# A change to a kernel

A Trainium2 kernel in raw Bass for eight cores. Each change is traced through the code before it is run; then its result is given, and at the end why.

## The inputs

From the reference program:

~~~python
D_MODEL = 2048
BATCH = 8
SEQ = 2048
DEPTH = 1
HEAD_DIM = 128
N_HEADS_SB = 8
N_HEADS_FOX = 8
D_SB = N_HEADS_SB * HEAD_DIM
D_FOX = N_HEADS_FOX * HEAD_DIM
D_FF = -(-8 * D_MODEL // (3 * 256)) * 256
Q_BLOCK = 128
RMS_EPS = 1e-6
SPLIT_SIZES = (D_SB, D_SB, D_SB, D_FOX, D_FOX, D_FOX, N_HEADS_FOX, D_MODEL, D_MODEL)
SPLIT_POINTS = (D_SB, 2 * D_SB, 3 * D_SB,
                3 * D_SB + D_FOX, 3 * D_SB + 2 * D_FOX, 3 * D_SB + 3 * D_FOX,
                3 * D_SB + 3 * D_FOX + N_HEADS_FOX,
                3 * D_SB + 3 * D_FOX + N_HEADS_FOX + D_MODEL)
D_IN = 3 * D_SB + 3 * D_FOX + N_HEADS_FOX + 2 * D_MODEL
kernel_name = "hybrid_stickbreak_forgetting_gated_block"
def setup_inputs(seed: int = 0) -> dict:
    key = jax.random.key(seed)
    ks = jax.random.split(key, 14)
    f32 = jnp.float32
    def dense(k, fan_in, fan_out):
        return jax.random.normal(k, (DEPTH, fan_in, fan_out), f32) * (fan_in ** -0.5)
    def gain(k):
        return 1.0 + 0.02 * jax.random.normal(k, (DEPTH, D_MODEL), f32)
    return {
        "x": jax.random.normal(ks[0], (BATCH, SEQ, D_MODEL), f32),
        "norm_mix_pre": gain(ks[1]),
        "norm_mix_post": gain(ks[2]),
        "w_in": dense(ks[3], D_MODEL, D_IN),
        "b_forget": 3.0 + 0.1 * jax.random.normal(ks[4], (DEPTH, N_HEADS_FOX), f32),
        "w_branch_sb": dense(ks[5], D_SB, D_MODEL),
        "w_branch_fox": dense(ks[6], D_FOX, D_MODEL),
        "w_out": dense(ks[7], D_MODEL, D_MODEL),
        "norm_ffn_pre": gain(ks[8]),
        "norm_ffn_post": gain(ks[9]),
        "w_ffn_gate": dense(ks[10], D_MODEL, D_FF),
        "w_ffn_up": dense(ks[11], D_MODEL, D_FF),
        "w_ffn_down": dense(ks[12], D_FF, D_MODEL),
    }
~~~

## The kernel

This version passes the check below. Parts that the changes do not touch are left out, as marked.

~~~python
import itertools
import numpy as np
import ml_dtypes
from contextlib import ExitStack
import concourse.bass as bass
import concourse.mybir as mybir
from concourse.bass_utils import run_bass_kernel_spmd
F32 = mybir.dt.float32
BF16 = mybir.dt.bfloat16
AF = mybir.ActivationFunctionType
ALU = mybir.AluOpType
D = 2048
S = 2048
NH = 8
DH = 128
DFF = 5632
DIN = 10248
KC = D // 128
FC = DFF // 128
NB = S // 128
NCH = S // 512
EPS = 1e-6
# ... lines 23 to 28 left out
class Res:
    __slots__ = ("name", "w", "rs")
    def __init__(self, name):
        self.name = name
        self.w = None
        self.rs = {}
# ... lines 35 to 39 left out
class Eng:
    def __init__(self, kb, name):
        self.kb = kb
# ... lines 43 to 48 left out
    def wait(self, ev):
# ... lines 50 to 52 left out
        self.prog.append(("w", sem, val))
        self.waited[sem] = val
    def tick(self):
        if self.count >= EPOCH:
            self.sem = self.kb.new_sem("e_" + self.name)
            self.own_sems.add(self.sem)
# ... lines 59 to 61 left out
    def replay(self, eng):
        for it in self.prog:
            if it[0] == "w":
                eng.wait_ge(it[1], it[2])
            else:
                _, calls, sem, inc = it
# ... lines 68 to 74 left out
class KB:
# ... lines 76 to 84 left out
    def new_sem(self, name):
        self.nsem += 1
        return self.stack.enter_context(self.nc.semaphore(f"{name}_{self.nsem}"))
# ... lines 88 to 110 left out
    def op(self, E, meth, kw, reads=(), writes=()):
        return self.group(E, [(meth, kw)], reads, writes)
    def group(self, E, calls, reads=(), writes=()):
        for ev in self._deps(reads, writes):
            if E is self.pe and ev[0] in E.own_sems:
                continue
            E.wait(ev)
        ev = E.tick()
        E.prog.append(("o", list(calls), ev[0], 1))
        self._commit(ev, reads, writes)
        return ev
    def dma(self, Q, ds, out, in_, reads=(), writes=(), gate=()):
        for r in gate:
            if r.w is not None:
                Q.wait(r.w)
        return self.dma_multi(Q, ds, [(out, in_)], reads, writes)
    def turn(self, Q, ds, out, in_, reads=(), writes=()):
        return self.dma_multi(Q, ds, [(out, in_)], reads, writes, "dma_start_transpose")
    def dma_multi(self, Q, ds, pairs, reads=(), writes=(), meth="dma_start"):
        for ev in self._deps(reads, writes):
            Q.wait(ev)
        Q.prog.append(("o", [(meth, dict(out=o, in_=i)) for o, i in pairs], ds.sem, 16))
        ds.count += 16 * len(pairs)
        ev = (ds.sem, ds.count)
        self._commit(ev, reads, writes)
        return ev
class Alloc:
# ... lines 138 to 149 left out
        for it in self.live:
# ... lines 151 to 153 left out
    def kill(self, res):
        keep = []
        for it in self.live:
            (self.dead if it[2] is res else keep).append(it)
        self.live = keep
# ... lines 159 to 177 left out
class Filler:
    def __init__(self, items, total):
        self.items = list(items)
        self.n = len(self.items)
        self.total = max(1.0, float(total))
        self.done = 0.0
        self.out = 0
    def tick(self, w=1.0):
        self.done += w
        want = min(self.n, int(self.n * self.done / self.total + 1e-6))
        while self.out < want:
            self.items[self.out]()
            self.out += 1
    def burst(self, k):
        while k > 0 and self.out < self.n:
            self.items[self.out]()
            self.out += 1
            k -= 1
    def flush(self):
        self.burst(self.n)
class Slot:
    def __init__(self, kb, name, shape, dtype, dma=False):
# ... lines 200 to 202 left out
        self.ds = kb.dsem(name) if dma else None
        self.kb = kb
# ... lines 205 to 207 left out
        kb = self.kb
        kb.al.n += 1
        return kb.nc.alloc_sbuf_tensor_at(f"{self.name}_v{kb.al.n}", shape, dtype, offset=self.off)
def build_nc(debug=None, upto=99):
    nc = bass.Bass("TRN2", target_bir_lowering=False)
    G = {}
    G["xT"] = nc.dram_tensor("xT", [D, S], F32, kind="ExternalInput").ap()
    G["xq"] = nc.dram_tensor("xq", [NCH, 128, KC, 512], F32, kind="ExternalInput").ap()
    G["wqkv_t"] = nc.dram_tensor("wqkv_t", [48, 128, KC, 128], F32, kind="ExternalInput").ap()
    G["wf_t"] = nc.dram_tensor("wf_t", [128, KC, 8], F32, kind="ExternalInput").ap()
    G["wg_t"] = nc.dram_tensor("wg_t", [32, 128, KC, 128], F32, kind="ExternalInput").ap()
    G["wb_t"] = nc.dram_tensor("wb_t", [KC, 128, 2 * NH, 128], F32, kind="ExternalInput").ap()
    G["wo_t"] = nc.dram_tensor("wo_t", [KC, 128, KC, 128], F32, kind="ExternalInput").ap()
    G["wgu_s"] = nc.dram_tensor("wgu_s", [FC // 2, 2, 128, 4096], F32, kind="ExternalInput").ap()
    G["wfd_t"] = nc.dram_tensor("wfd_t", [KC, 128, FC, 128], F32, kind="ExternalInput").ap()
    G["gains_d"] = nc.dram_tensor("gains", [128, 4 * KC], F32, kind="ExternalInput").ap()
    G["bf_d"] = nc.dram_tensor("bfg", [128, 128], F32, kind="ExternalInput").ap()
    G["cbf_d"] = nc.dram_tensor("cbf", [128, 4 * 128], BF16, kind="ExternalInput").ap()
    G["cf_d"] = nc.dram_tensor("cf32", [128, 2 * 128], F32, kind="ExternalInput").ap()
    G["outT"] = nc.dram_tensor("outT", [D, S], F32, kind="ExternalOutput").ap()
    G["OTs"] = nc.dram_tensor("OTs", [2 * NH, DH, S], BF16).ap()
    G["mixs"] = nc.dram_tensor("mixs", [D, S], F32).ap()
    G["hs"] = nc.dram_tensor("hs", [D, S], F32).ap()
    G["wob"] = nc.dram_tensor("wob", [KC, 128, KC, 128], BF16).ap()
    G["fd"] = nc.dram_tensor("fd", [12, 7, 128, 1024], BF16).ap()
    G["ad"] = nc.dram_tensor("ad", [FC, 128, S], BF16).ap()
    G["ffs"] = nc.dram_tensor("ffs", [D, S], F32).ap()
    G["dbg"] = None
    if debug is not None:
        G["dbg"] = {k: nc.dram_tensor("dbg_" + k, shp, dt, kind="ExternalOutput").ap()
                    for k, (shp, dt) in debug.items()}
    with ExitStack() as top:
        arena = top.enter_context(nc.sbuf_tensor("arena", [128, 212736], mybir.dt.uint8))
        kb = KB(nc, top)
        kb.al = Alloc(nc)
        banks = []
# ... lines 244 to 251 left out
        with nc.Block() as block:
            @block.sync
            def _(e):
                kb.sp.replay(e)
            @block.tensor
            def _(e):
                kb.pe.replay(e)
            @block.scalar
            def _(e):
                kb.act.replay(e)
            @block.vector
            def _(e):
                kb.dve.replay(e)
            @block.gpsimd
            def _(e):
                kb.pool.replay(e)
    return nc
def _emit(nc, kb, banks, pairs, G, upto):
    PE, ACT, DVE, POOL, SP = kb.pe, kb.act, kb.dve, kb.pool, kb.sp
    al = kb.al
# ... lines 272 to 276 left out
    OTs, mixs, hs, ffs, dbg = G["OTs"], G["mixs"], G["hs"], G["ffs"], G["dbg"]
    final_events = []
    cbf = Slot(kb, "cbf", [128, 4 * 128], BF16, dma=True)
    cf = Slot(kb, "cf", [128, 2 * 128], F32, dma=True)
    gains = Slot(kb, "gains", [128, 4 * KC], F32, dma=True)
# ... lines 282 to 286 left out
    ones_bf = cbf.t[:, 0:128]
# ... lines 288 to 292 left out
    TH = 1024
    rstd2 = Slot(kb, "rstd2", [128, TH], F32)
# ... lines 295 to 298 left out
    for r_ in uR:
# ... lines 300 to 302 left out
    def finish():
        last = {}
        for sem, val in final_events:
            last[sem] = max(val, last.get(sem, 0))
        for ev in last.items():
            SP.wait(ev)
    def rstd_from_banks(bank_ids, dst_t, dst_r, col0, tmp):
        for i, bi in enumerate(bank_ids):
            bt, br = banks[bi]
            sl = slice(col0 + i * 512, col0 + (i + 1) * 512)
            kb.op(DVE, "tensor_scalar", dict(out=tmp.t[:, 0:512], in0=bt[:, :], scalar1=1.0 / D, scalar2=EPS,
                                             op0=ALU.mult, op1=ALU.add), writes=[br, tmp.r])
            kb.op(ACT, "activation", dict(out=tmp.t[:, 0:512], in_=tmp.t[:, 0:512], func=AF.Ln), writes=[tmp.r])
            kb.op(ACT, "activation", dict(out=dst_t[:, sl], in_=tmp.t[:, 0:512], func=AF.Exp, scale=-0.5),
                  reads=[tmp.r], writes=[dst_r])
# ... lines 318 to 322 left out
    NW = 6
# ... lines 324 to 329 left out
    def take():
        b_ = ring[cnt["r"] % 3]
        cnt["r"] += 1
        return b_
    def ptake():
        b_ = pring[cnt["p"] % 2]
        cnt["p"] += 1
        return b_
    def load_w(upto_n, after=()):
        while cnt["w"] < min(len(wseq), upto_n):
# ... lines 340 to 342 left out
            dst = wbf[n % NW]
            kb.dma(POOL, dst.ds, dst.t[:, :, :], wqkv_t[kind * 24 + j * 8 + i], writes=[dst.r], gate=after)
    def mk_qkv(par):
        sets = []
# ... lines 347 to 357 left out
    def evict(E, dst_ap, dst_r, bank, scale=None):
        bt, br_ = bank
        if E is ACT:
            kw = dict(out=dst_ap, in_=bt, func=AF.Copy)
# ... lines 362 to 369 left out
    def proj_tile(n, tc, E):
        kind, i, j = wseq[n]
        w = wbf[n % NW]
        dst = qkv[i % 2][kind][j]
        st_ = {}
        def half(hf_):
            def f():
                if hf_ == 0:
                    st_["b"] = ptake()
                bt, br_ = st_["b"]
                ks = range(8 * hf_, 8 * hf_ + 8)
                kb.group(PE, [("matmul", dict(out=bt[:, :], lhsT=w.t[:, k, :],
                                              rhs=uT.t[:, k, tc * 512:(tc + 1) * 512],
                                              start=(k == 0), stop=(k == KC - 1))) for k in ks],
                         reads=[w.r, uR[tc]], writes=[br_])
                if hf_ == 1:
                    evict(E, dst.t[:, tc * 512:(tc + 1) * 512], dst.c[tc], (bt[:, :], br_), SCALE if j == 0 else None)
            return f
        def vhalf(hf_):
            def f():
                if hf_ == 0:
                    st_["b"] = ptake()
                bt, br_ = st_["b"]
                for a in (2 * hf_, 2 * hf_ + 1):
                    t0 = tc * 512 + a * 128
                    kb.group(PE, [("matmul", dict(out=bt[:, a * 128:(a + 1) * 128], lhsT=uT.t[:, k, t0:t0 + 128],
                                                  rhs=w.t[:, k, :], start=(k == 0), stop=(k == KC - 1)))
                                  for k in range(KC)],
                             reads=[w.r, uR[tc]], writes=[br_])
                if hf_ == 1:
                    evict(E, dst.t[:, 4 * tc:4 * tc + 4, 0:128], dst.c[tc], (bt.rearrange("p (a b) -> p a b", a=4), br_))
# ... lines 401 to 415 left out
    def norm_sq(tc, j):
        bt, br = banks[6 + tc % 2]
# ... lines 418 to 467 left out
    load_w(2, after=[xs[2].r])
    load_w(4, after=[xs[7].r])
# ... lines 470 to 482 left out
    load_w(6, after=[xs[1].r])
# ... lines 484 to 501 left out
    NKE, NWT = 6, 11
    Wb = [Slot(kb, f"W{i}", [128, 512], BF16) for i in range(4)]
    WT = [Slot(kb, f"WT{i}", [128, 4, 128], BF16, dma=True) for i in range(NWT)]
    be = [Slot(kb, f"be{i}", [128, 512], BF16) for i in range(NKE)]
# ... lines 506 to 514 left out
    for qb in range(NB):
        hi = (qb + 1) * 128
        n = hi
        while hi > 0:
            lo = max(0, hi - 512)
# ... lines 520 to 524 left out
    def sb_A(g, par, qb, n, lo, hi):
        qT, kT, V = qkv[par][0]
        w = hi - lo
        b_, k_, i_, w_, wt = be[g % NKE], ke[g % NKE], In[0], Wb[g % 4], WT[g % NWT]
# ... lines 529 to 534 left out
        kb.group(PE, calls, reads=[qT.c[qb // 4], cbf.r] + kT.c[lo // 512:(hi - 1) // 512 + 1], writes=[zr])
# ... lines 536 to 539 left out
    def sb_S(g, qb, n, lo, hi):
        w = hi - lo
        b_, k_, i_, w_, wt = be[g % NKE], ke[g % NKE], In[0], Wb[g % 4], WT[g % NWT]
# ... lines 543 to 549 left out
    def sb_B(g, hh, par, qb, n, lo, hi):
# ... lines 551 to 554 left out
        nb = (hi - lo) // 128
# ... lines 556 to 569 left out
    def acc(j):
        bt, br_ = banks[6 + j // 2]
# ... lines 572 to 581 left out
        kb.group(PE, calls, reads=[kT.c[b // 4], qT.c[c], cbf.r], writes=[rz])
# ... lines 583 to 596 left out
        kb.group(PE, calls, reads=[V.c[b // 4], p.r], writes=brs)
# ... lines 598 to 624 left out
    def tiles(ns, tcs, then=None):
        out = []
        for n in ns:
            kind, _, j = wseq[n]
# ... lines 629 to 652 left out
    def at(off, name, shape, dtype, dma=False):
        al.top = off
        end = off + int(np.prod(shape[1:])) * (2 if dtype == BF16 else 4)
        for o, e, r in al.live:
            assert not (o < end and off < e), (name, r.name)
        return Slot(kb, name, shape, dtype, dma=dma)
    def gate_tile(w, tc, bi):
        bt, br_ = banks[bi]
        def half(hf_):
            def f():
                kb.group(PE, [("matmul", dict(out=bt[:, :], lhsT=w.t[:, k, :], rhs=uT.t[:, k, tc * 512:(tc + 1) * 512],
                                              start=(k == 0), stop=(k == KC - 1)))
                              for k in range(8 * hf_, 8 * hf_ + 8)], reads=[w.r, uR[tc]], writes=[br_])
            return f
        return [half(0), half(1)]
    def load_A(c):
        for j, src in ((0, wg_t[c]), (1, wg_t[KC + c]), (2, wb_t[c])):
            dst = wg[c % 2][j]
# ... lines 671 to 676 left out
    for i in range(NH):
# ... lines 678 to 681 left out
        fl = Filler(items, 2 * 22)
        fl2 = Filler(late, 2 * 18)
        for t0 in range(0, NU, GR):
# ... lines 685 to 691 left out
            if i == NH - 1 and t0 in (12, 16, 20, 28):
                a_ = {12: 0, 16: 3, 20: 8, 28: 11}[t0]
# ... lines 694 to 729 left out
    for sl in [OT1] + wg[0] + wg[1]:
# ... lines 731 to 735 left out
    NQ = S // 512
    mix_res = [[Res(f"mix{c}_{q}") for q in range(NQ)] for c in range(KC)]
    h_res = [[Res(f"h{c}_{q}") for q in range(NQ)] for c in range(KC)]
    ff_res = [[Res(f"ff{c}_{q}") for q in range(NQ)] for c in range(KC)]
    a_res = [[Res(f"a{f}_{q}") for q in range(NQ)] for f in range(FC)]
    ad = G["ad"]
    wgu_s = G["wgu_s"]
# ... lines 743 to 745 left out
    def at(off_kb, name, shape, dtype, dma=False):
        return at_b(base + int(off_kb * 1024), name, shape, dtype, dma=dma)
    def drop(*slots):
        for s_ in slots:
            al.kill(s_.r)
    stores = {}
    def st2(sl, kind="p"):
        if (sl.name, kind) not in stores:
            stores[(sl.name, kind)] = kb.dsem("st_" + kind + sl.name)
        return stores[(sl.name, kind)]
    def stat_mm(bi, sq_ap, sq_res, c):
        sb_t, sb_r = banks[bi]
        kb.op(PE, "matmul", dict(out=sb_t[:, :], lhsT=ones_bf, rhs=sq_ap, start=(c == 0), stop=(c == KC - 1)),
              reads=[sq_res, cbf.r], writes=[sb_r])
# ... lines 760 to 765 left out
        for r_ in rr:
            al.register(merged.off, merged.off + KC * TH * 2, r_)
    WO = 156.75
    named = {}
    def sat(off, name, shape, dtype):
        sl = at(off, name, shape, dtype)
        if name not in named:
            named[name] = kb.dsem(name)
        sl.ds = named[name]
# ... lines 775 to 783 left out
        return (OT1, EARLY_H.index(hh)) if hh in EARLY_H else (OT2, LATE_H.index(hh))
    def load_OT(hf, tile):
        heads_ = EARLY_H if tile is OT1 else LATE_H
        for a_ in range(0, len(heads_), len(heads_) // 2):
# ... lines 788 to 791 left out
    nb = {"a": 0, "w": 0}
    def P5(hf, filler):
        for c in range(KC):
            wgs, wgf, wb = wg[c % 2]
            first = hf == 0 and c == 0
# ... lines 797 to 803 left out
            def gates(tc):
                q = 2 * hf + tc
                tsl = slice(q * 512, (q + 1) * 512)
# ... lines 807 to 847 left out
    def load_wo(c):
        dst = wo[nb["w"] % 3]
        nb["w"] += 1
        kb.dma(SP, dst.ds, dst.t[:, :, :], wob[c], reads=[wob_r], writes=[dst.r])
    def WOUT(hf, filler, bset):
        pend = []
# ... lines 854 to 856 left out
        for c in range(KC):
            w = wo[(w0 + c) % 3]
            parts = [range(0, 12), range(12, 16)] if c == 0 else [range(0, 16)]
            bb = [banks[bset[(n + tc) % len(bset)]] for tc in range(2)]
            for ks in parts:
                for tc in range(2):
                    bt, br_ = bb[tc]
# ... lines 864 to 869 left out
            for tc in range(2):
                bt, br_ = bb[tc]
# ... lines 872 to 885 left out
    def hpass_items(hf, sbank0, xh, mh, sqh):
        jobs = [(c, tc) for c in range(KC) for tc in range(2)]
        NJ = len(jobs)
# ... lines 889 to 892 left out
        def load(n):
            if n < NJ:
                c, tc, q, tsl = where(n)
# ... lines 896 to 898 left out
        def make(n):
            c, tc, q, tsl = where(n)
            xx, mm = xh[n % len(xh)], mh[n % len(mh)]
            kb.op(DVE, "scalar_tensor_tensor", dict(out=mm.t[:, :], in0=mm.t[:, :], scalar=gains.t[:, KC + c:KC + c + 1],
                                                    in1=rstdm.t[:, tc * 512:(tc + 1) * 512], op0=ALU.mult, op1=ALU.mult),
                  reads=[gains.r, rstdm.r], writes=[mm.r])
            kb.op(POOL, "tensor_tensor", dict(out=mm.t[:, :], in0=mm.t[:, :], in1=xx.t[:, :], op=ALU.add),
                  reads=[xx.r], writes=[mm.r])
            kb.dma(POOL, st2(mm), hs[c * 128:(c + 1) * 128, tsl], mm.t[:, :], reads=[mm.r], writes=[h_res[c][q]])
        def square(n):
            mm, qq = mh[n % len(mh)], sqh[n % len(sqh)]
            kb.op(ACT, "activation", dict(out=qq.t[:, :], in_=mm.t[:, :], func=AF.Square), reads=[mm.r], writes=[qq.r])
        def stat(n):
            c, tc, q, tsl = where(n)
            qq = sqh[n % len(sqh)]
            stat_mm(sbank0 + tc, qq.t[:, :], qq.r, c)
        def item(n):
            def f():
                if n == 0:
                    load(0)
                    load(1)
                load(n + 2)
                if n < NJ:
                    make(n)
                if 1 <= n <= NJ:
                    square(n - 1)
                if 3 <= n:
                    stat(n - 3)
            return f
        def fin():
            rstd_from_banks([sbank0, sbank0 + 1], rstd2.t, rstd2.r, 0, tmpH[0])
        return [item(n) for n in range(NJ + 3)] + [fin]
    tmpH = [tmpB]
    FORM_B = {1: 0, 5: 1, 2: 2, 3: 3, 4: 4, 6: 5, 7: 6}
    def u2_items(hf, Ft, FR, hb):
        def load(k):
            if k < 8:
                for i, sl in enumerate(hb[k % len(hb)]):
                    r = k + 8 * i
                    kb.dma(SP, sl.ds, sl.t[:, :], hs[r * 128:(r + 1) * 128, hf * TH:(hf + 1) * TH],
                           reads=[h_res[r][2 * hf], h_res[r][2 * hf + 1]], writes=[sl.r])
        def mk(k):
            def f():
                if len(hb) > 1:
                    load(k + 1)
                pr = hb[k % len(hb)]
                for i, sl in enumerate(pr):
                    r = k + 8 * i
                    kb.op(DVE, "scalar_tensor_tensor",
                          dict(out=sl.t[:, :], in0=sl.t[:, :], scalar=gains.t[:, 2 * KC + r:2 * KC + r + 1],
                               in1=rstd2.t[:, :], op0=ALU.mult, op1=ALU.mult),
                          reads=[gains.r, rstd2.r], writes=[sl.r])
                B11, B12 = pr[0].t[:, 0:512], pr[0].t[:, 512:1024]
                B21, B22 = pr[1].t[:, 0:512], pr[1].t[:, 512:1024]
                rr = [pr[0].r, pr[1].r]
                for p, a_, b_, op in ((1, B11, B22, ALU.add), (5, B22, None, None), (2, B11, None, None),
                                      (3, B12, B22, ALU.subtract), (4, B21, B11, ALU.subtract),
                                      (6, B11, B12, ALU.add), (7, B21, B22, ALU.add)):
                    dst = Ft.t[:, FORM_B[p], k, :]
                    if b_ is None:
                        kb.op(ACT, "activation", dict(out=dst, in_=a_, func=AF.Copy), reads=rr, writes=[FR[FORM_B[p]]])
                    else:
                        kb.op(DVE, "tensor_tensor", dict(out=dst, in0=a_, in1=b_, op=op), reads=rr,
                              writes=[FR[FORM_B[p]]])
                if len(hb) == 1:
                    load(k + 1)
            return f
        return [lambda: load(0)] + [mk(k) for k in range(8)]
    def mkF(off, name):
        Ft = at(off, name, [128, 7, 8, 512], BF16)
        FR = [Res(f"{name}_{p}") for p in range(7)]
        for i, r_ in enumerate(FR):
            al.register(Ft.off + 8192 * i, Ft.off + 8192 * (i + 1), r_)
        return Ft, FR
    nofill = Filler([], 1)
    N0 = 12
    FORM_A = {1: (0, 3, ALU.add), 5: (0, 1, ALU.add), 2: (2, 3, ALU.add), 3: (0, None, None), 4: (3, None, None),
# ... lines 976 to 1013 stand in the diff
    load_wo(0)
    load_wo(1)
    load_wo(2)
    load_OT(1, OT1)
    load_OT(1, OT2)
    WOUT(0, nofill, [0, 1, 2, 3])
    drop(*wo)
    xh = [sat(WO + 2 * i, f"xh{i}", [128, 512], F32) for i in range(4)]
    mh = [sat(WO + 8 + 2 * i, f"mh{i}", [128, 512], F32) for i in range(2)]
    mh += [sat(WO + 20 + 2 * i, f"mh{2 + i}", [128, 512], F32) for i in range(3)]
    sqh = [at(WO + 26 + i, f"sqh{i}", [128, 512], BF16) for i in range(3)]
    fl = Filler(hpass_items(0, 6, xh, mh, sqh), 28)
    P5(1, fl)
    fl.flush()
    drop(*xh, *mh, *sqh)
    wo = mk_wo()
    nb["w"] = 0
    load_wo(0)
    load_wo(1)
    load_wo(2)
    al.kill(uT.r)
    for r_ in uR:
        al.kill(r_)
    drop(OT1, OT2, *s1, *s2, m1, m2)
    for w_ in wg:
        drop(*w_)
    hb = [[at(108 + 8 * i + 4 * j, f"hb{i}{j}", [128, TH], F32, dma=True) for j in range(2)] for i in range(2)]
    F = [mkF(0, "F0"), None]
    MAT = FC // 2
# ... lines 1043 to 1045 left out
    def mk_dring():
        out = [at(92 + 2 * i, f"formd{i}", [128, 8, 128], BF16) for i in range(8)]
        for sl, ds in zip(out, dring_ds):
            sl.ds = ds
# ... lines 1050 to 1052 left out
    segs = [[(m, i, (0,)) for i in range(N0) for m in range(2)],
            [(m, i, (0, 1)) for i in range(N0, MAT) for m in range(2)],
            [(m, i, (1,)) for i in range(N0) for m in range(2)]]
    sets = []
    steps = []
    seg_end = []
    for si, seg in enumerate(segs):
        s0 = len(sets)
        sets += seg
        if si == 1:
            steps += [(s_, p) for s_ in range(s0, len(sets)) for p in ORDER]
        else:
            steps += [(s0, p) for p in (5, 2, 1)]
            for s_ in range(s0, len(sets)):
                nx = [(s_ + 1, p) for p in (5, 2, 1)] if s_ + 1 < len(sets) else []
                steps += [(s_, 3), (s_, 4)] + nx[0:1] + [(s_, 6)] + nx[1:2] + [(s_, 7)] + nx[2:3]
        seg_end.append(len(steps))
    nS = [len(segs[0]), len(segs[0]) + len(segs[1])]
    is_d = [m == 1 and i < N0 for m, i, _ in sets]
    slot_of = [(s_ - nS[0]) % 2 if nS[0] <= s_ < nS[1] else 0 for s_ in range(len(sets))]
    staged = [s_ for s_ in range(len(sets)) if not is_d[s_]]
    prodS = [(s_, p) for s_ in staged for p in PORD]
    prodD = [(s_, p) for s_ in range(len(sets)) if is_d[s_] for p in PORD]
    use_at = {sp: n for n, sp in enumerate(steps)}
    ready = [10 ** 9] * len(sets)
    nxt = {s_: next((x for x in staged if x > s_ and slot_of[x] == slot_of[s_]), None) for s_ in staged}
    freeS, freeD = list(range(10)), list(range(8))
    held = {}
    npr = [0, 0]
    def load_stage(s_, now):
        m, i, hs_ = sets[s_]
        sl = stage[slot_of[s_]]
        kb.dma(SP, sl.ds, sl.t[:, :, :].rearrange("p a b -> p (a b)"), wgu_s[i, m], writes=[sl.r])
        ready[s_] = now + (4 if len(hs_) == 2 else 7)
    def produce(now, most):
        while npr[1] < len(prodD):
            s_, p = prodD[npr[1]]
            if not freeD or use_at[(s_, p)] > now + 16 or (s_ > nS[0] and now < dring_from[0]):
                break
            npr[1] += 1
            j = freeD.pop(0)
# ... lines 1094 to 1100 stand in the diff
            due = use_at[(s_, p)] <= now + 2
            if not due and (not freeS or now < ready[s_] or k_ >= most or use_at[(s_, p)] > now + 15):
                return
            npr[0] += 1
            j = freeS.pop(0)
            sl, dst = stage[slot_of[s_]], formw[j]
            held[(s_, p)] = (dst, j)
            a_, b_, op = FORM_A[p]
            o = dst.t[:, :, :].rearrange("p a b -> p (a b)")
            if b_ is None:
                kb.op(ACT, "activation", dict(out=o, in_=sl.t[:, a_, :], func=AF.Copy), reads=[sl.r], writes=[dst.r])
            else:
                k_ += 1
                kb.op(DVE, "tensor_tensor", dict(out=o, in0=sl.t[:, a_, :], in1=sl.t[:, b_, :], op=op),
                      reads=[sl.r], writes=[dst.r])
            if p == PORD[-1]:
                if s_ == nS[1] - 1:
                    drop(stage[1])
                    dring[:] = mk_dring()
                    dring_from[0] = now
                if nxt[s_] is not None:
                    load_stage(nxt[s_], now)
    dring_from = [10 ** 9]
# ... lines 1124 to 1126 left out
    fl = Filler(u2_items(0, F[0][0], F[0][1], hb) + pre_items, KC - 1)
    WOUT(1, fl, [0, 1, 2, 3])
    fl.flush()
    al.kill(merged.r)
    for rr in mgR:
        for r_ in rr:
            al.kill(r_)
    drop(*wo, *hb[0], *hb[1], *mixst, *sqm, tmpB)
    sg = [at(164 + 2 * i, f"sg{i}", [128, 512], F32) for i in range(4)] + [None] * 4
    hb1 = [[at(172 + 4 * j, f"hbx{j}", [128, TH], F32, dma=True) for j in range(2)]]
    snap = [[at(180 + 6 * h + 2 * j, f"sn{h}_{j}", [128, 512], F32) for j in range(3)] for h in range(2)]
# ... lines 1138 to 1143 left out
    def evict_gu(s_, p, h):
        m, i, hs_ = sets[s_]
        par = (s_ % 2) if len(hs_) == 1 else h
        bi = par
        P, R, X = banks[0 + bi], banks[2 + bi], banks[4 + (h if len(hs_) == 2 else 0)]
        sn = snap[par]
        if p in (5, 2, 1):
            src = {5: P, 2: R, 1: X}[p]
            dst = sn[{1: 0, 2: 1, 5: 2}[p]]
            kb.op(ACT, "activation", dict(out=dst.t[:, :], in_=src[0][:, :], func=AF.Copy), writes=[src[1], dst.r])
            if p == 1:
                for j in (1, 2):
                    kb.op(POOL, "tensor_tensor", dict(out=sn[0].t[:, :], in0=sn[0].t[:, :], in1=sn[j].t[:, :],
# ... lines 1157 to 1159 left out
        src = {3: P, 4: R, 6: P, 7: R}[p]
        g = sg[4 * h + cidx]
        if m == 0:
            if p in (3, 4):
                kb.op(ACT, "activation", dict(out=g.t[:, :], in_=src[0][:, :], func=AF.Silu), writes=[src[1], g.r])
            else:
                kb.op(DVE, "tensor_tensor", dict(out=g.t[:, :], in0=src[0][:, :], in1=sn[0].t[:, :], op=ALU.add),
                      reads=[sn[0].r], writes=[src[1], g.r])
# ... lines 1168 to 1171 left out
        if p in (3, 4):
            kb.op(DVE, "tensor_tensor", dict(out=ao.t[:, :], in0=src[0][:, :], in1=g.t[:, :], op=ALU.mult),
                  reads=[g.r], writes=[src[1], ao.r])
        else:
            tp = sn[2 if p == 6 else 1]
            kb.op(DVE, "tensor_tensor", dict(out=tp.t[:, :], in0=src[0][:, :], in1=sn[0].t[:, :], op=ALU.add),
                  reads=[sn[0].r], writes=[src[1], tp.r])
            kb.op(DVE, "tensor_tensor", dict(out=ao.t[:, :], in0=tp.t[:, :], in1=g.t[:, :], op=ALU.mult),
# ... lines 1180 to 1182 left out
        kb.dma(SP, ao.ds, ad[f, :, q * 512:(q + 1) * 512], ao.t[:, :], reads=[ao.r], writes=[a_res[f][q]])
    def gu_step(n):
        s_, p = steps[n]
        m, i, hs_ = sets[s_]
        w, j = held.pop((s_, p))
        for h in hs_:
            par = (s_ % 2) if len(hs_) == 1 else h
            P, R, X = banks[0 + par], banks[2 + par], banks[4 + (h if len(hs_) == 2 else 0)]
            bt, br_ = {5: P, 3: P, 6: P, 2: R, 4: R, 7: R, 1: X}[p]
            Ft, FR = F[h]
            fi = FORM_B[p]
            kb.group(PE, [("matmul", dict(out=bt[:, :], lhsT=w.t[:, k, :], rhs=Ft.t[:, fi, k, :],
                                          start=(p in (5, 2, 1) and k == 0), stop=(k == 7),
                                          skip_group_check=(p in (3, 4, 6, 7)))) for k in range(8)],
                     reads=[w.r, FR[fi]], writes=[br_])
            evict_gu(s_, p, h)
        (freeD if is_d[s_] else freeS).append(j)
        if n == seg_end[0] - 1:
            drop(*dring)
            stage[1] = at(92, "stage1", [128, 4, 1024], F32, dma=True)
            load_stage(nS[0] + 1, n)
        produce(n, 2 if len(hs_) == 2 else 1)
    hp1 = hpass_items(1, 6, xh, mh, sqh)
    nA = seg_end[0]
    fl = Filler(hp1, int(nA * 0.55))
    fl2 = None
    for n in range(nA):
        gu_step(n)
        if fl.out < fl.n:
            fl.tick()
        else:
            if fl2 is None:
                drop(*xh, *mh, *sqh, tmpH[0])
                F[1] = mkF(108, "F1")
                fl2 = Filler(u2_items(1, F[1][0], F[1][1], hb1), nA - n - 6)
            fl2.tick()
    fl2.flush()
    drop(*hb1[0])
    for i in range(4):
        sg[4 + i] = at(172 + 2 * i, f"sg{4 + i}", [128, 512], F32)
    for n in range(seg_end[0], seg_end[1]):
        gu_step(n)
    al.kill(F[0][0].r)
    for r_ in F[0][1]:
# ... lines 1227 to 1233 stand in the diff
    def load_a(hf, gi):
        sl = asl[(11 * hf + gi) % NSL]
        kb.dma(SP, sl.ds, sl.t[:, :, :], ad[4 * gi:4 * gi + 4, :, hf * TH:(hf + 1) * TH].rearrange("f p t -> p f t"),
               reads=[a_res[4 * gi + i][2 * hf + j] for i in range(4) for j in range(2)], writes=[sl.r])
    for n in range(seg_end[1], seg_end[2]):
        gu_step(n)
        j = n - seg_end[1]
        if j in (40, 64):
# ... lines 1242 to 1303 stand in the diff
                final_events.append(ev)
                load(n + LA)
# ... lines 1306 to 1334 stand in the diff
        return b_
    ALLG = range(11)
    for hf in range(2):
# ... lines 1338 to 1344 stand in the diff
            fl = nofill
        for c in range(hold_c):
            n = KC * hf + c
            wdc = wd[n % 3]
            if c < 2:
                if c == 0:
# ... lines 1351 to 1364 stand in the diff
            fl.tick()
        if hf == 0:
# ... lines 1367 to 1407 stand in the diff
    s = np.arange(128)[None, :]
    cb = np.concatenate([
        np.ones((128, 128)),
        np.where(s >= j, NEG, 0.0),
        np.where(j > s, NEG, 0.0),
        np.eye(128),
    ], axis=1).astype(ml_dtypes.bfloat16)
    cfm = np.concatenate([(j <= s).astype(np.float32), np.ones((128, 128), np.float32)], axis=1)
    return np.ascontiguousarray(cb), np.ascontiguousarray(cfm)
def make_in_maps(inputs, cores):
    cb, cfm = _consts()
    g = np.stack([np.asarray(inputs[k], np.float32)[0] for k in
                  ("norm_mix_pre", "norm_mix_post", "norm_ffn_pre", "norm_ffn_post")])
    gains = np.ascontiguousarray(g.reshape(4, KC, 128).transpose(2, 0, 1).reshape(128, 4 * KC))
    bfg = np.ascontiguousarray(np.broadcast_to(
        np.tile(np.asarray(inputs["b_forget"], np.float32)[0], NB)[None, :], (128, 128)))
    def tiles(w):
        w = np.asarray(w, np.float32)
        K_, N_ = w.shape
        return np.ascontiguousarray(w.reshape(K_ // 128, 128, N_ // 128, 128).transpose(2, 1, 0, 3))
    def quads(w):
        K_, N_ = w.shape
        t = w.reshape(2, K_ // 256, 128, N_ // 256, 2, 128).transpose(3, 2, 4, 0, 1, 5)
# ... lines 1431 to 1434 left out
    shared = {
# ... lines 1436 to 1440 left out
        "wgu_s": np.ascontiguousarray(np.stack([quads(np.asarray(inputs["w_ffn_gate"], np.float32)[0]),
                                                quads(np.asarray(inputs["w_ffn_up"], np.float32)[0])], axis=1)),
        "wfd_t": tiles(np.asarray(inputs["w_ffn_down"], np.float32)[0]),
        "gains": gains, "bfg": bfg, "cbf": cb, "cf32": cfm,
# ... lines 1445 to 1447 left out
    for b in cores:
# ... lines 1449 to 1451 left out
        maps.append(m)
# ... lines 1453 to 1459 left out
~~~

## The check

Each version is built for the chip and then run in the instruction-level simulator with its race detector on. The run must end, and the outputs must be finite and agree with the reference within bounds. A version can fail by a data race, a semaphore race, a deadlock, NaN or inf, wrong values, a read of memory that it has not written, or a refusal by the build. The simulator fills memory that was never written with NaN and refuses most reads of bytes that still belong to an earlier tile. The race detector takes semaphore waits and drains, with what follows from them, as order. Queue order serves between TensorE's matmuls and transposes, except in the row-tile case below; on another engine it does not order a compute instruction's write after an earlier compute instruction's read, whatever the distance. It also counts as data races, when nothing orders them, two engines on one PSUM bank and 32-partition quadrant, reads included; two matmuls from different row tiles of one tiling mode into one bank and quadrant; and two Pool instructions in which different Q7 cores both read or both write the same 16 partitions, the cores being counted from each operand's start partition. A wait on an engine's compute instruction covers its earlier compute instructions. Most reads of SBUF or PSUM bytes last written under another tensor's name are refused, padding included.

## Change 1, to the kernel above

~~~diff
--- before.py
+++ after.py
@@ -976,38 +976,30 @@
               6: (2, 0, ALU.subtract), 7: (1, 3, ALU.subtract)}
     PORD = (5, 2, 6, 1, 3, 4, 7)
     fd = G["fd"]
-    fd_res = [[Res(f"fd{i}_{j}") for j in range(2)] for i in range(N0)]
-    ps = [at(WO + 20 * i, f"ps{i}", [128, 4, 512], F32, dma=True) for i in range(2)]
-    pf = at(WO + 28, "pf", [128, 7, 512], BF16, dma=True)
+    fd_res = [[Res(f"fd{i}_{j}") for j in range(7)] for i in range(N0)]
+    ps = at(WO + 20, "ps", [128, 4, 1024], F32, dma=True)
+    pf = [at(WO + 2 * i, f"pf{i}", [128, 1024], BF16, dma=True) for i in range(6)]
     def pre_load(j):
-        if j < 2 * N0:
-            i, hv = j // 2, j % 2
-            kb.dma(SP, ps[j % 2].ds, ps[j % 2].t[:, :, :],
-                   wgu_s[i, 1].rearrange("p (a b) -> p a b", a=4)[:, :, hv * 512:(hv + 1) * 512], writes=[ps[j % 2].r])
+        if j < N0:
+            kb.dma(SP, ps.ds, ps.t[:, :, :].rearrange("p a b -> p (a b)"), wgu_s[j, 1], writes=[ps.r])
     def pre_make(j):
-        def f():
-            i, hv = j // 2, j % 2
-            if j == 0:
-                pre_load(0)
-            pre_load(j + 1)
-            src = ps[j % 2]
-            for x, p in enumerate(PORD):
-                a_, b_, op = FORM_A[p]
-                o = pf.t[:, x, :]
-                if b_ is None:
-                    kb.op(ACT, "activation", dict(out=o, in_=src.t[:, a_, :], func=AF.Copy), reads=[src.r],
-                          writes=[pf.r])
-                else:
-                    kb.op(DVE, "tensor_tensor", dict(out=o, in0=src.t[:, a_, :], in1=src.t[:, b_, :], op=op),
-                          reads=[src.r], writes=[pf.r])
-            kb.dma(SP, pf.ds, fd[i, :, :, hv * 512:(hv + 1) * 512].rearrange("x p b -> p x b"), pf.t[:, :, :],
-                   reads=[pf.r], writes=[fd_res[i][hv]])
-        return f
+        for x, p in enumerate(PORD):
+            a_, b_, op = FORM_A[p]
+            dst = pf[(7 * j + x) % 6]
+            if b_ is None:
+                kb.op(ACT, "activation", dict(out=dst.t[:, :], in_=ps.t[:, a_, :], func=AF.Copy), reads=[ps.r],
+                      writes=[dst.r])
+            else:
+                kb.op(DVE, "tensor_tensor", dict(out=dst.t[:, :], in0=ps.t[:, a_, :], in1=ps.t[:, b_, :], op=op),
+                      reads=[ps.r], writes=[dst.r])
+            kb.dma(SP, dst.ds, fd[j, x], dst.t[:, :], reads=[dst.r], writes=[fd_res[j][x]])
+        pre_load(j + 1)
     load_OT(0, OT2)
-    fl = Filler([pre_make(j) for j in range(2 * N0)], 29)
+    pre_load(0)
+    fl = Filler([(lambda j: (lambda: pre_make(j // 2) if j % 2 == 1 else None))(j) for j in range(2 * N0)], 2 * N0)
     P5(0, fl)
     fl.flush()
-    drop(*ps, pf)
+    drop(ps, *pf)
     wo = mk_wo()
     mixst = [at(WO + 29.5 + 2 * i, f"mixst{i}", [128, 512], F32, dma=True) for i in range(3)]
     sqm = [at(WO + 35.5 + i, f"sqm{i}", [128, 512], BF16) for i in range(2)]
@@ -1094,7 +1086,7 @@
             dst = dring[j]
             held[(s_, p)] = (dst, j)
             kb.dma(SP, dst.ds, dst.t[:, :, :].rearrange("p a b -> p (a b)"), fd[sets[s_][1], PORD.index(p)],
-                   reads=fd_res[sets[s_][1]], writes=[dst.r])
+                   reads=[fd_res[sets[s_][1]][PORD.index(p)]], writes=[dst.r])
         k_ = 0
         while npr[0] < len(prodS):
             s_, p = prodS[npr[0]]
@@ -1227,7 +1219,11 @@
         al.kill(r_)
     wd = [at(11 * i, f"wd{i}", [128, FC, 128], BF16, dma=True) for i in range(2)]
     NSL = 17
-    asl = [at(22 + 8 * i, f"as{i}", [128, 4, TH], BF16, dma=True) for i in range(4)] + [None] * (NSL - 4)
+    F1_ORDER = (5, 2, 1, 3, 4, 6, 7)
+    a_off = [22 + 8 * i for i in range(4)] + [108 + 8 * FORM_B[p] for p in F1_ORDER] + [56 + 8 * i for i in range(6)]
+    asl = [at(a_off[i], f"as{i}", [128, 4, TH], BF16, dma=True) for i in range(4)] + [None] * (NSL - 4)
+    def mk_as(i):
+        asl[i] = at(a_off[i], f"as{i}", [128, 4, TH], BF16, dma=True)
     def load_wd(n, c):
         dst = wd[n % 3]
         kb.dma(POOL, dst.ds, dst.t[:, :, :], wfd_t[c], writes=[dst.r])
@@ -1242,62 +1238,64 @@
             load_wd(j // 64, j // 64)
         if j in (88, 104, 120, 136):
             load_a(0, (j - 88) // 16)
-    al.kill(F[1][0].r)
-    for r_ in F[1][1]:
-        al.kill(r_)
+        s_, p = steps[n]
+        if j == 0:
+            al.kill(F[1][0].r)
+        if s_ == len(sets) - 1:
+            al.kill(F[1][1][FORM_B[p]])
+            i = 4 + F1_ORDER.index(p)
+            mk_as(i)
+            load_a(0, i)
     drop(stage[0], *dring, *formw, *sg, *snap[0], *snap[1], *aout)
-    for i in range(4, NSL):
-        asl[i] = at(22 + 8 * i, f"as{i}", [128, 4, TH], BF16, dma=True)
-    wd.append(at(158, "wd2", [128, FC, 128], BF16, dma=True))
-    ffst = [at(169 + 2 * i, f"ffst{i}", [128, 512], F32, dma=True) for i in range(2)]
-    sqf = [at(173 + i, f"sqf{i}", [128, 512], BF16) for i in range(2)]
-    fll = [at(175 + 2 * i, f"fl{i}", [128, 512], F32, dma=True) for i in range(5)]
-    hll = [at(185 + 2 * i, f"hl{i}", [128, 512], F32, dma=True) for i in range(5)]
+    for i in range(11, NSL):
+        mk_as(i)
+    wd.append(at(164, "wd2", [128, FC, 128], BF16, dma=True))
+    ffst = [at(175 + 2 * i, f"ffst{i}", [128, 512], F32, dma=True) for i in range(2)]
+    sqf = [at(179 + i, f"sqf{i}", [128, 512], BF16) for i in range(2)]
+    fll = [at(181 + 2 * i, f"fl{i}", [128, 512], F32, dma=True) for i in range(5)]
+    hll = [at(104 + 2 * i if i < 2 else 187 + 2 * i, f"hl{i}", [128, 512], F32, dma=True) for i in range(5)]
     rstd3 = rstdm
     load_wd(2, 2)
-    for gi in range(4, 11):
-        load_a(0, gi)
     for gi in range(0, 6):
         load_a(1, gi)
-    def final_items(hf, jobs, ff_sb=None):
+    def final_items(jobs, tail):
         NJ = len(jobs)
         LA = len(hll) - 1
-        n0 = nb["f"]
-        nb["f"] += NJ
+        n0, h0 = nb["f"], nb["h"]
+        nb["h"] += NJ
+        if not tail or jobs[0][1] == 2:
+            nb["f"] += NJ
         def load(n):
             if n < NJ:
-                c, tc = jobs[n]
-                q = 2 * hf + tc
-                tsl = slice(q * 512, (q + 1) * 512)
-                hh_ = hll[(n0 + n) % len(hll)]
-                kb.dma(SP, hh_.ds, hh_.t[:, :], hs[c * 128:(c + 1) * 128, tsl], reads=[h_res[c][q]], writes=[hh_.r])
-                if ff_sb is None:
+                c, q, lo, w = jobs[n]
+                tsl = slice(q * 512 + lo, q * 512 + lo + w)
+                hh_ = hll[(h0 + n) % len(hll)]
+                kb.dma(SP, hh_.ds, hh_.t[:, 0:w], hs[c * 128:(c + 1) * 128, tsl], reads=[h_res[c][q]], writes=[hh_.r])
+                if q < 3:
                     ff_ = fll[(n0 + n) % len(fll)]
-                    kb.dma(SP, ff_.ds, ff_.t[:, :], ffs[c * 128:(c + 1) * 128, tsl], reads=[ff_res[c][q]],
+                    kb.dma(SP, ff_.ds, ff_.t[:, 0:w], ffs[c * 128:(c + 1) * 128, tsl], reads=[ff_res[c][q]],
                            writes=[ff_.r])
         def start():
             for n in range(LA):
                 load(n)
         def mk(n):
             def f():
-                c, tc = jobs[n]
-                q = 2 * hf + tc
-                tsl = slice(q * 512, (q + 1) * 512)
-                hh_ = hll[(n0 + n) % len(hll)]
-                if ff_sb is None:
+                c, q, lo, w = jobs[n]
+                tsl = slice(q * 512 + lo, q * 512 + lo + w)
+                hh_ = hll[(h0 + n) % len(hll)]
+                if q < 3:
                     ff_ = fll[(n0 + n) % len(fll)]
-                    ft, fr = ff_.t[:, :], ff_.r
+                    ft, fr = ff_.t[:, 0:w], ff_.r
                 else:
-                    ft, fr = ff_sb[0].t[:, c, :], ff_sb[1][c]
-                kb.op(DVE, "scalar_tensor_tensor", dict(out=ft, in0=ft, scalar=gains.t[:, 3 * KC + c:3 * KC + c + 1],
-                                                        in1=rstd3.t[:, tc * 512:(tc + 1) * 512], op0=ALU.mult,
-                                                        op1=ALU.mult),
-                      reads=[gains.r, rstd3.r], writes=[fr])
-                kb.op(POOL if n % 2 == 0 or hf == 0 else DVE, "tensor_tensor",
-                      dict(out=ft, in0=ft, in1=hh_.t[:, :], op=ALU.add), reads=[hh_.r], writes=[fr])
-                if hf == 0:
+                    ft, fr = ffb.t[:, c, lo:lo + w], ffR[c]
+                col = (q % 2) * 512 + lo
+                kb.op(DVE, "tensor_tensor", dict(out=ft, in0=ft, in1=rstd3.t[:, col:col + w], op=ALU.mult),
+                      reads=[rstd3.r], writes=[fr])
+                kb.op(DVE if tail else POOL, "tensor_tensor", dict(out=ft, in0=ft, in1=hh_.t[:, 0:w], op=ALU.add),
+                      reads=[hh_.r], writes=[fr])
+                if not tail:
                     ev = kb.dma(POOL, st2(ff_), outT[c * 128:(c + 1) * 128, tsl], ft, reads=[fr])
-                elif ff_sb is None:
+                elif q < 3:
                     ev = kb.dma(ACT, st2(ff_, "a"), outT[c * 128:(c + 1) * 128, tsl], ft, reads=[fr])
                 else:
                     ev = kb.dma(ACT, st_out, outT[c * 128:(c + 1) * 128, tsl], ft, reads=[fr])
@@ -1306,29 +1304,35 @@
             return f
         return start, [mk(n) for n in range(NJ)]
     st_out = kb.dsem("st_out")
-    nb.update(f=0, d=0, m=0)
-    def down_mm(hf, wdc, bt, br_, tc, gis, last):
+    nb.update(f=0, h=0, d=0, m=0)
+    def down_mm(hf, wdc, bt, br_, tc, gis, lo=0, w=512):
         for gi in gis:
             sl = asl[(11 * hf + gi) % NSL]
-            kb.group(PE, [("matmul", dict(out=bt[:, :], lhsT=wdc.t[:, 4 * gi + j, :],
-                                          rhs=sl.t[:, j, tc * 512:(tc + 1) * 512],
+            kb.group(PE, [("matmul", dict(out=bt[:, 0:w], lhsT=wdc.t[:, 4 * gi + j, :],
+                                          rhs=sl.t[:, j, tc * 512 + lo:tc * 512 + lo + w],
                                           start=(gi + j == 0), stop=(gi == 10 and j == 3))) for j in range(4)],
                      reads=[wdc.r, sl.r], writes=[br_])
     pend = []
-    def down_ev(hf, c, tc, bt, br_):
+    def stat_w(bi, sf, c, lo, w):
+        sb_t, sb_r = banks[bi]
+        first, last = (hold_c if w < 512 else 0), (hold_c - 1 if bi == 7 and hold_c < KC and w == 512 else KC - 1)
+        kb.op(PE, "matmul", dict(out=sb_t[:, lo:lo + w], lhsT=ones_bf, rhs=sf.t[:, 0:w], start=(c == first),
+                                 stop=(c == last)), reads=[sf.r, cbf.r], writes=[sb_r])
+    def down_ev(hf, c, tc, bt, br_, lo=0, w=512):
         fs, sf = ffst[nb["m"] % 2], sqf[nb["m"] % 2]
         nb["m"] += 1
         q = 2 * hf + tc
+        kw = dict(in_=bt[:, 0:w], func=AF.Copy, scale=gains.t[:, 3 * KC + c:3 * KC + c + 1])
         if q == 3:
-            kb.op(ACT, "activation", dict(out=ffb.t[:, c, :], in_=bt[:, :], func=AF.Copy), writes=[br_, ffR[c]])
+            kb.op(ACT, "activation", dict(out=ffb.t[:, c, lo:lo + w], **kw), reads=[gains.r], writes=[br_, ffR[c]])
         else:
-            kb.op(ACT, "activation", dict(out=fs.t[:, :], in_=bt[:, :], func=AF.Copy), writes=[br_, fs.r])
+            kb.op(ACT, "activation", dict(out=fs.t[:, :], **kw), reads=[gains.r], writes=[br_, fs.r])
             kb.dma(ACT, fs.ds, ffs[c * 128:(c + 1) * 128, q * 512:(q + 1) * 512], fs.t[:, :],
                    reads=[fs.r], writes=[ff_res[c][q]])
-        kb.op(ACT, "activation", dict(out=sf.t[:, :], in_=bt[:, :], func=AF.Square), writes=[br_, sf.r])
+        kb.op(ACT, "activation", dict(out=sf.t[:, 0:w], in_=bt[:, 0:w], func=AF.Square), writes=[br_, sf.r])
         if pend:
-            stat_mm(*pend.pop(0))
-        pend.append((6 + tc, sf.t[:, :], sf.r, c))
+            stat_w(*pend.pop(0))
+        pend.append((6 + tc if w == 512 else 6 - lo // 256, sf, c, lo, w))
     def bank():
         b_ = banks[nb["d"] % 6]
         nb["d"] += 1
@@ -1338,7 +1342,7 @@
         early = {0: 4, 1: 6}[hf]
         hold_c = KC - 3 if hf == 1 else KC
         if hf == 1:
-            fin_s, fin_i = final_items(0, [(c, tc) for c in range(KC) for tc in range(2)])
+            fin_s, fin_i = final_items([(c, tc, 0, 512) for c in range(KC) for tc in range(2)], False)
             fl = Filler(fin_i, 11)
             fin_s()
         else:
@@ -1351,14 +1355,14 @@
                     bb = [[bank(), bank()] for _ in range(2)]
                     for c2 in range(2):
                         for tc in range(2):
-                            down_mm(hf, wd[(n + c2) % 3], *bb[c2][tc], tc, range(0, early), False)
+                            down_mm(hf, wd[(n + c2) % 3], *bb[c2][tc], tc, range(0, early))
                 for tc in range(2):
-                    down_mm(hf, wdc, *bb[c][tc], tc, range(early, 11), False)
+                    down_mm(hf, wdc, *bb[c][tc], tc, range(early, 11))
                     down_ev(hf, c, tc, *bb[c][tc])
             else:
                 b2 = [bank(), bank()]
                 for tc in range(2):
-                    down_mm(hf, wdc, *b2[tc], tc, ALLG, False)
+                    down_mm(hf, wdc, *b2[tc], tc, ALLG)
                     down_ev(hf, c, tc, *b2[tc])
             if n + 3 < 2 * KC:
                 load_wd(n + 3, (n + 3) % KC)
@@ -1367,41 +1371,62 @@
             for gi in range(6, 11):
                 load_a(1, gi)
             drop(*asl[5:11])
-            ffb = at(22 + 40, "ffb", [128, KC, 512], F32)
+            ffb = at(124, "ffb", [128, KC, 512], F32)
             ffR = [Res(f"ffb{c}") for c in range(KC)]
             for r_ in ffR:
                 al.register(ffb.off, ffb.off + KC * 2048, r_)
             while pend:
-                stat_mm(*pend.pop(0))
+                stat_w(*pend.pop(0))
             rstd_from_banks([6, 7], rstd3.t, rstd3.r, 0, rstd2)
     fl.flush()
-    fll += [at(94 + 2 * i, f"flx{i}", [128, 512], F32, dma=True) for i in range(4)]
-    hll += [at(102 + 2 * i, f"hlx{i}", [128, 512], F32, dma=True) for i in range(4)]
-    fin_s, fin_i = None, []
-    for tc in range(2):
+    fll += [at(156 + 2 * i, f"flx{i}", [128, 512], F32, dma=True) for i in range(4)]
+    hll += [at(108 + 2 * i, f"hlx{i}", [128, 512], F32, dma=True) for i in range(4)]
+    f0, i0 = final_items([(c_, 2, 0, 512) for c_ in range(KC)], True)
+    f0()
+    subs = [(0, 0, 512), (1, 0, 256), (1, 256, 256)]
+    work = []
+    def step(k):
+        while k > 0 and work:
+            work.pop(0)()
+            k -= 1
+    def rstd_part(bi, lo, w, col):
+        bt, br = banks[bi]
+        kb.op(DVE, "tensor_scalar", dict(out=rstd2.t[:, 0:w], in0=bt[:, lo:lo + w], scalar1=1.0 / D, scalar2=EPS,
+                                         op0=ALU.mult, op1=ALU.add), writes=[br, rstd2.r])
+        if w < 512:
+            b2, r2 = banks[6 - lo // 256]
+            kb.op(DVE, "scalar_tensor_tensor", dict(out=rstd2.t[:, 0:w], in0=b2[:, lo:lo + w], scalar=1.0 / D,
+                                                    in1=rstd2.t[:, 0:w], op0=ALU.mult, op1=ALU.add),
+                  writes=[r2, rstd2.r])
+        kb.op(ACT, "activation", dict(out=rstd2.t[:, 0:w], in_=rstd2.t[:, 0:w], func=AF.Ln), writes=[rstd2.r])
+        kb.op(ACT, "activation", dict(out=rstd3.t[:, col:col + w], in_=rstd2.t[:, 0:w], func=AF.Exp, scale=-0.5),
+              reads=[rstd2.r], writes=[rstd3.r])
+    for si, (tc, lo, w) in enumerate(subs):
         for c in range(hold_c, KC):
-            b_ = bank()
-            down_mm(1, wd[(KC + c) % 3], b_[0], b_[1], tc, ALLG, False)
-            if tc == 1 and c == hold_c:
+            b_ = banks[nb["d"] % 5]
+            nb["d"] += 1
+            down_mm(1, wd[(KC + c) % 3], b_[0], b_[1], tc, ALLG, lo, w)
+            if si > 0 and c == hold_c:
                 while pend:
-                    stat_mm(*pend.pop(0))
-                rstd_from_banks([6], rstd3.t, rstd3.r, 0, rstd2)
-                fin_s, fin_i = final_items(1, [(c_, 0) for c_ in range(KC)])
-                fin_s()
-                fin_i = iter(fin_i)
-            down_ev(1, c, tc, *b_)
-            if tc == 1:
-                for it in itertools.islice(fin_i, 5):
-                    it()
-    for it in fin_i:
-        it()
+                    stat_w(*pend.pop(0))
+                rstd_part(6 + subs[si - 1][0], subs[si - 1][1], subs[si - 1][2], (512 * (si - 1), 512)[si - 1 > 0])
+                if si == 1:
+                    work += i0
+                else:
+                    f1, i1 = final_items([(c_, 3, 0, 256) for c_ in range(KC)], True)
+                    work += [f1] + i1
+                    step(1)
+            down_ev(1, c, tc, *b_, lo, w)
+            if si > 0:
+                step(5 if si == 1 else 4)
+    step(99)
     while pend:
-        stat_mm(*pend.pop(0))
-    rstd_from_banks([7], rstd3.t, rstd3.r, 512, rstd2)
-    fin_s, fin_i = final_items(1, [(c_, 1) for c_ in range(KC)], (ffb, ffR))
-    fin_s()
-    for it in fin_i:
-        it()
+        stat_w(*pend.pop(0))
+    rstd_part(7, 256, 256, 768)
+    f1, i1 = final_items([(c_, 3, 256, 256) for c_ in range(KC)], True)
+    f1()
+    work += i1
+    step(99)
     finish()
 def _consts():
     j = np.arange(128)[:, None]
~~~

### Trace

1. The hunks, in order.
 - Hunk 1: the pre-forms use one full stage `ps` [128,4,1024] F32 (WO+20 to WO+36) and six `pf` [128,1024] BF16 slots (WO to WO+12). `fd_res` becomes 12 x 7, and the filler has 24 items, the odd ones working.
 - Hunk 2: the `dring` load reads one `fd_res` entry.
 - Hunk 3: the `asl` offsets move to `a_off`, and `mk_as` is added.
 - Hunk 4: F1 forms are killed one at a time in the last set, and each is replaced by an activation slot. `wd2`, `ffst`, `sqf`, `fll` and `hll` move. `final_items` takes jobs (c, q, lo, w), and `nb["h"]` is new.
 - Hunk 5: `down_mm` and `down_ev` take lo and w, the gain moves to the eviction, and `stat_w` is new.
 - Hunks 6 and 7: call forms only.
 - Hunk 8: `ffb`, `flx` and `hlx` move. The tail is cut into `subs` of 512, 256 and 256 columns, with `rstd_part`.

2. Pre-forms. For j=0, x=0..5 fill pf0..pf5 and x=6 refills pf0. The refill writes `dst.r`, so it waits on the store from pf0, which read it through pf0's own `dst.ds`. `pre_load(j + 1)` comes after the seven readers and writes `ps.r`. `fd[j, x]` is [128,1024], and x is the index in PORD. The `dring` load uses `PORD.index(p)`, with the matching res. `fl.flush()` emits all twelve before P5 ends. Each byte that `dring` reads has a writer and a wait.

3. Space in the pre-form stage. Only 35 to 36 KiB past WO is new at the upper end. `mixst` and `sqm` later cover 29.5 to 37.5 with no other drop than `ps` and `pf`. The offsets inside `mk_wo` are left out, so WO+8 to WO+12 cannot be confirmed from it. P5(1) puts `mh` there, which at least shows it is free then.

4. Activation slots. FORM_B gives offsets 116, 124, 108, 132, 140, 148, 156 for slots 4..10, and 56..96 for slots 11..16. Can slot 4 overwrite form 5 too early? The last set's step 5 is the last reader of that form: set s-1 used 5, 2, 1 before it, and s-1's remaining steps 6 and 7 use other forms. The kill follows `gu_step(n)`, so the matmul is already recorded. `load_a(0, i)` needs `a_res` for q 0 and 1, written in segments 0 and 1. Placement is sound.

5. Space at the top. `hll` ends at 187+2*4+2 = 197 KiB = 201,728 bytes above the base. 212,736 - 201,728 leaves 11,008 for the base. The printed base slots are cbf 1,024, cf 1,024, gains 256 and rstd2 4,096, and rstdm, if [128,1024] F32, is 4,096: 10,496. A [128,128] F32 forget-bias tile would add 512, giving exactly 11,008. Some base lines are left out, so the total is not proved, but no printed line exceeds it.

6. Overlays after hf 0. The second half uses slots 11..16 and 0..4, so slot 4 at 116..124 stays live. `ffb` takes 124..156, `flx` 156..164 and `hlx` 108..116. All three lie on dropped slots 5..10, clear of slot 4.

7. Values. Eviction stores ff*gain, while `Square` reads the raw bank, so the mean square has no gain in it. The final op multiplies by rstd and adds h. This agrees algebraically with the old form. `scale=gains.t[:, ...]` is a [128,1] pointer, legal for ScalarE.

8. Statistics. With `hold_c` 13, bank 7 sums c=0..12 over 512 columns. At si=1, `rstd_part(6,0,512,0)` empties bank 6. Then c=13..15 of columns 0..255 go to bank 6 with start at c=13. At si=2 the sum is bank 7 plus bank 6, into rstd column 512. Columns 256..511 go to bank 5, which `nb["d"] % 5` no longer hands out. Is any open group's bit state cleared? No: start hits only banks already read or evicted. `scalar_tensor_tensor` has one PSUM input, and VectorE accepts one.

9. Ring order in the tail. `f0()` loads c=0..7 of q=2, all stored by the main loop. Later loads, up to c=15, are emitted at si of 1 or more, after si=0 stored c=13..15. i0 has 16 items: 5 x 3 = 15 run at si=1, and `step(1)` at si=2 takes the last. Then 12 steps run f1 and c=0..10 of the first q=3 half. `step(99)` emits c=11..15. Each `hll` slot is reloaded only after its add is recorded.

10. Stores of q=3. Each goes by `kb.dma(ACT, st_out, ...)` with `reads=[fr]`, where fr is `ffR[c]` and covers both halves. In the first half the event for c is (st_out, 16*(c+1)): 16 for c=0, 32 for c=1, 256 for c=15. In the old code, each `ffR[c]` was stored once and never written again, so only `finish` waited on `st_out`, for the total. Does anything now wait for a middle value?

11. It does. The second half's item for c=0 does `tensor_tensor` on `ffb.t[:, 0, 256:512]` with `writes=[fr]`. `_deps` over a write takes in earlier readers (its body is left out, but every reused slot with a store relies on this). DVE therefore waits for `st_out` >= 16, then 32 for c=1, and so on. The columns differ, but the res does not.

12. Are the other increments ordered after that wait? By then ACT has the first-half stores for c=0..15 in its program, fed by DVE adds that come earlier in DVE's queue. Nothing holds the store of c=1 until DVE has seen 16. Two or more stores are thus in flight on one semaphore. The Trainium skill's DMA page says that completion is not FIFO per issuing engine, and that when two DMAs share a semaphore a wait for the earlier one can pass on the later one's partial increments. The wait for 16 can be met by increments of store 0 or of stores 1, 2 and later.

13. Could it be skipped? `Eng.wait` records what was waited on per semaphore, and DVE has no earlier wait on `st_out`, so 16 is emitted. `SP.wait` in `finish` is on another engine and wants the grand total, 512. No per-slot semaphore stands in: other stores use `st2(ff_, "a")`, one per slot, but q=3 uses the single `st_out`.

14. Weighing. The bytes behind the wait are disjoint columns, so no wrong data follows from it. The wait itself is ambiguous on every schedule, because the sixteen increments are unordered against it. The banks, slots and values traced above close. The space total is the remaining uncertainty, since it would be met at build time. The forecast is a semaphore race on `st_out` in the last column half.

Verdict before the run: it fails with a semaphore race (chance of passing: 8 in 100).

### Result

The version failed with a semaphore race.

~~~text
SemaphoreRace: DVE (I-40585) waits for semaphore $230 d_st_out_131 >= 16, which can be met by Activation (I-34473) (incremented it to 16) and also by Activation (I-34511) (incremented it to 256): on hardware the wait may pass after either.
~~~

## Trying a fix

Steps 10 to 12 found this: `st_out` is `d_st_out_131`, Activation's stores of c=0 and c=15 reach 16 and 256, and DVE waits for 16 through `ffR[c]`. The halves share no bytes, so one res per half removes the wait.

~~~diff
--- before.py
+++ after.py
@@ -1288,5 +1288,5 @@
                     ft, fr = ff_.t[:, 0:w], ff_.r
                 else:
-                    ft, fr = ffb.t[:, c, lo:lo + w], ffR[c]
+                    ft, fr = ffb.t[:, c, lo:lo + w], ffR[2 * c + lo // 256]
                 col = (q % 2) * 512 + lo
                 kb.op(DVE, "tensor_tensor", dict(out=ft, in0=ft, in1=rstd3.t[:, col:col + w], op=ALU.mult),
@@ -1325,5 +1325,6 @@
         kw = dict(in_=bt[:, 0:w], func=AF.Copy, scale=gains.t[:, 3 * KC + c:3 * KC + c + 1])
         if q == 3:
-            kb.op(ACT, "activation", dict(out=ffb.t[:, c, lo:lo + w], **kw), reads=[gains.r], writes=[br_, ffR[c]])
+            kb.op(ACT, "activation", dict(out=ffb.t[:, c, lo:lo + w], **kw), reads=[gains.r],
+                  writes=[br_] + ffR[2 * c + lo // 256:2 * c + (lo + w) // 256])
         else:
             kb.op(ACT, "activation", dict(out=fs.t[:, :], **kw), reads=[gains.r], writes=[br_, fs.r])
@@ -1373,5 +1374,5 @@
             drop(*asl[5:11])
             ffb = at(124, "ffb", [128, KC, 512], F32)
-            ffR = [Res(f"ffb{c}") for c in range(KC)]
+            ffR = [Res(f"ffb{c}_{h}") for c in range(KC) for h in range(2)]
             for r_ in ffR:
                 al.register(ffb.off, ffb.off + KC * 2048, r_)
~~~

Each half of `ffb` is now stored once and never written after its store, so only `finish` waits on `st_out`, for the full 512. A 512-column eviction writes both res, a 256-column one its own, and the slices give exactly that. No space or semaphore is added. The remaining risk is a second fault hidden behind the first, in the moved slots or the split statistics; the trace found none there. Chance of passing: 88 in 100.

The patched version passed the check.

The run confirms that one res per half removes the refused wait and that no second fault was behind it. The run does not single out the widened write in `down_ev`, and the patched version was not run on a chip. The patch cures the fault: the halves share no bytes, so it gives up neither an overlap nor a part of the change. The printed lines show no other place that needs the same mend.

## Why change 1 failed

A wait for at least a count is safe against an increment that it did not count if that increment is ordered after the wait, or after the increments that the wait counted. For the wait for 16, the first-half stores of c=1..15 on `st_out` had neither order. The rule is the detector's, and the Trainium skill's DMA page gives the same arithmetic for two DMAs sharing one semaphore. Before the change, each `ffR[c]` had one store and no later write, so no middle count was waited for.

On a chip the wait might pass early, but it guards columns 0..255 while DVE touches 256..511, so no value would change. Only the checker objects.

The trace in hindsight. The forecast was right, and steps 10 to 12 decided it. The result confirms the wait that step 11 inferred from the left-out body of `_deps`.

One remark in step 2 is false: it says that `fl.flush()` emits all twelve pre-forms before P5 ends, but the call stands after `P5(0, fl)`. It still stands before `drop(ps, *pf)`, so nothing in the forecast hangs on it.

Step 3 (`mk_wo`) and step 5 (the space total) rested on left-out lines. The patched version moves no buffer and passes, so both doubts are settled for the build. Its pass also bears out the values and the statistics of steps 7 and 8 and the ring order of step 9.

To carry over. When a change splits a buffer's work into column parts but keeps one dependency object, list the new waits this creates. Check whether any falls on a middle count of a semaphore that several DMAs in flight share.
